# A change to a kernel

A Trainium2 kernel in raw Bass. Each change is traced through the code before it is run; then its result is given, and at the end why.

## The inputs

From the reference program:

~~~python
D_MODEL = 1024
BATCH = 1
SEQ = 256
DEPTH = 1
DEC_BATCH = 1
DEC_SEQ = 1024
PAST_LEN = 128
N_ATT_HEADS = 16
N_KV_GROUPS = 4
ATT_HEAD_DIM = D_MODEL // N_ATT_HEADS
ATT_WIDTH = N_ATT_HEADS * ATT_HEAD_DIM
KV_WIDTH = N_KV_GROUPS * ATT_HEAD_DIM
WINDOW = 128
BLOCK = 128
N_MLSTM_HEADS = 4
MLSTM_WIDTH = D_MODEL
MLSTM_HEAD_DIM = MLSTM_WIDTH // N_MLSTM_HEADS
CHUNK = 128
FORGET_BIAS = 3.0
D_FF = 2816
CONV_WIDTH = 3
EPS = 1e-6
SPLIT_SIZES = (ATT_WIDTH, KV_WIDTH, KV_WIDTH,
               MLSTM_WIDTH, MLSTM_WIDTH, MLSTM_WIDTH, MLSTM_WIDTH,
               2 * N_MLSTM_HEADS, 2 * N_MLSTM_HEADS, 2 * D_MODEL)
IN_WIDTH = int(sum(SPLIT_SIZES))
SPLIT_POINTS = tuple(int(c) for c in np.cumsum(SPLIT_SIZES)[:-1])
kernel_name = "hybrid_bidir_mlstm_swa_encoder"
F32 = jnp.float32
_drawn_inputs = setup_inputs
def setup_inputs(seed: int = 0) -> dict:
    key = jax.random.key(seed)
    ks = jax.random.split(key, 20)
    nrm = lambda k, shape, s: jax.random.normal(k, shape, F32) * s
    gain = lambda k, n: 1.0 + nrm(k, (DEPTH, n), 0.05)
    return {
        "x_prompt": nrm(ks[0], (BATCH, SEQ, D_MODEL), 1.0),
        "x_sample": nrm(ks[1], (DEC_BATCH, DEC_SEQ, D_MODEL), 1.0),
        "pre_mix_norm": gain(ks[2], D_MODEL),
        "w_in": nrm(ks[3], (DEPTH, D_MODEL, IN_WIDTH), D_MODEL ** -0.5),
        "b_in": nrm(ks[4], (DEPTH, IN_WIDTH), 0.02),
        "attn_sink": nrm(ks[5], (DEPTH, N_ATT_HEADS), 0.5),
        "mlstm_norm": gain(ks[6], MLSTM_WIDTH),
        "w_att_branch": nrm(ks[7], (DEPTH, ATT_WIDTH, D_MODEL), ATT_WIDTH ** -0.5),
        "w_mlstm_branch": nrm(ks[8], (DEPTH, MLSTM_WIDTH, D_MODEL), MLSTM_WIDTH ** -0.5),
        "w_out": nrm(ks[9], (DEPTH, D_MODEL, D_MODEL), D_MODEL ** -0.5),
        "post_mix_norm": gain(ks[10], D_MODEL),
        "pre_ffn_norm": gain(ks[11], D_MODEL),
        "w_ffn_up": nrm(ks[12], (DEPTH, D_MODEL, 2 * D_FF), D_MODEL ** -0.5),
        "ffn_conv_w": nrm(ks[13], (DEPTH, CONV_WIDTH, D_FF), CONV_WIDTH ** -0.5),
        "ffn_conv_b": nrm(ks[14], (DEPTH, D_FF), 0.02),
        "w_ffn_down": nrm(ks[15], (DEPTH, D_FF, D_MODEL), D_FF ** -0.5),
        "post_ffn_norm": gain(ks[16], D_MODEL),
    }
def setup_inputs(seed=0):
    import zlib
    import numpy as np
    out = dict(_drawn_inputs(seed))
    spreads = {}
    factors = {'attn_sink': 7.523, 'ffn_conv_b': 4.97}
    for name, (base, spread) in spreads.items():
        noise = np.random.default_rng([zlib.crc32(name.encode()), seed]).standard_normal(out[name].shape)
        drawn = base * np.exp(spread * noise) if base else spread * noise
        out[name] = __import__('jax').numpy.asarray(drawn.astype(out[name].dtype))
    for name, factor in factors.items():
        out[name] = (out[name] * factor).astype(out[name].dtype)
    return out
~~~

## The kernel

This version passes the check below. Parts that the changes do not touch are left out, as marked.

~~~python
import numpy as np
import concourse.bass as bass
from concourse import mybir
F32 = mybir.dt.float32
F32R = mybir.dt.float32r
ALU = mybir.AluOpType
ACT = mybir.ActivationFunctionType
AX = mybir.AxisListType
P = 128
D = 1024
KT = D // P
SEQ_A, SEQ_B = 256, 1024
# ... lines 13 to 30 left out
M_UNITS, A_UNITS = 8, 7
U_B = 1 + HEADS * (M_UNITS + A_UNITS)
# ... lines 33 to 41 left out
A_TAKE = [0, 1, 3, 4, 6]
# ... lines 43 to 56 left out
def m_unit(h, k):
    return 1 + (M_UNITS + A_UNITS) * h + k
def a_unit(h, k):
    return 1 + (M_UNITS + A_UNITS) * h + M_UNITS + k
# ... lines 61 to 65 left out
SLOTS = 5
def unit_tables():
    last = [("if", 0, 2)]
    for h in range(HEADS):
        last += [("M", h, 3 * k + 2 if k < 4 else 21) for k in range(M_UNITS)]
# ... lines 71 to 80 left out
    last = {}
# ... lines 82 to 86 left out
        last[bank] = (eng, count[eng])
    return out, count
GROUPS, GROUP_COUNT = group_tables()
def lin(f, h):
    if isinstance(h, int):
        return f(h)
    a, b = f(0), f(1)
    assert f(2) == 2 * b - a
    return h * (b - a) + a if b != a else a
def build(nc, w, xt, cols, bvo, sink, outs):
# ... lines 97 to 110 left out
    unit_h = at("unit_h", 0, [P, SLOTS, KT, P], F32R)
    unit_l = at("unit_l", 20480, [P, SLOTS, KT, P], F32R)
    unit_raw = at("unit_raw", 20480, [P, SLOTS, KT, P])
# ... lines 114 to 200 left out
    s_unit = [sem(f"unit_landed{k}") for k in range(SLOTS)]
# ... lines 202 to 314 left out
    def bank_free(eng, key_of, h):
        who = GROUPS[key_of(h if isinstance(h, int) else 1)][4]
# ... lines 317 to 348 left out
    with ctx_block as block:
        @block.sync
        def _(sp):
# ... lines 352 to 354 left out
            def load(unit_of, h):
                n1 = unit_of(1 if not isinstance(h, int) else h)
                slot = n1 % SLOTS
                if n1 >= SLOTS:
                    sp.wait_ge(d_done, lin(lambda k: GROUPS[LAST_GROUP[unit_of(k) - SLOTS]][0] + 1, h))
                sp.dma_start(unit_raw[:, slot], w[bass.ds(lin(unit_of, h), 1)]
                             .rearrange("o p (k c) -> (o p) k c", c=P)).then_inc(s_unit[slot], 16)
# ... lines 362 to 372 left out
            def m_loads(h, gates_h):
                for k in range(M_UNITS):
                    load(lambda hh, k=k: m_unit(hh + 1, k), h)
# ... lines 376 to 382 left out
            def a_loads(h):
                for k in range(A_UNITS):
                    load(lambda hh, k=k: a_unit(hh, k), h)
# ... lines 386 to 389 left out
            m_first = [lambda k=k: load(lambda hh: m_unit(0, k), 0) for k in range(M_UNITS)]
# ... lines 391 to 405 left out
            for k in range(5, M_UNITS):
# ... lines 407 to 426 left out
            def load_b(p, i=None, step=0):
                src = w[dram_unit(p):dram_unit(p) + 1] if i is None else w[bass.ds(i * step + dram_unit(p), 1)]
# ... lines 429 to 431 left out
                sp.wait_ge(s_split, done if i is None else i * step + done)
# ... lines 433 to 479 left out
            with sp.Fori(0, KT // 2) as i:
                for g in range(6):
                    s, (a, b) = g // 3, ACH[g % 3]
                    sp.wait_ge(b_mix, i * 6 + (3 * KT + g - 1))
                    for n, src in enumerate((gs[bass.ds(i * 4 + s, 1), :, a:b], mb_d[bass.ds(i * 2 + s, 1), :, a:b])):
                        sp.dma_start(g_ld[:, g % 2, n, 0:b - a], src.rearrange("o p t -> (o p) t")
                                     ).then_inc(s_gl[g % 2], 16)
                    if g % 3 == 2:
                        load_b(B_AB + 5 + s, i, 2)
            sp.wait_ge(b_done, 6 * KT)
            sp.dma_start(xr[0][:], xt[:, :, 0:WIN].rearrange("k p t -> p k t")).then_inc(s_xr, 16)
            for p in range(B_AB + 13, B_UP[0] + 2):
                load_b(p)
            def store_x1(g):
                sp.wait_ge(n_x1, KT * (g + 1))
                sp.dma_start(x1_d[g].rearrange("k p t -> p k t"), x1[g][:]).then_inc(s_x1, 16)
            store_x1(0)
            for p in range(B_UP[0] + 2, B_UP[0] + 6):
                load_b(p)
            sp.wait_ge(n_h2, KT)
            sp.wait_ge(s_x1, 16)
            sp.dma_start(xr[1][:], xt[:, :, T - WIN:T].rearrange("k p t -> p k t")).then_inc(s_xr, 16)
            load_many(B_UP[0] + 6, B_UP[0] + 24)
            store_x1(1)
            load_many(B_UP[0] + 24, B_UP[0] + 30)
            sp.wait_ge(n_h2, 2 * KT)
            sp.dma_start(h2_d.rearrange("k p t -> p k t"), xr[1][:]).then_inc(s_h2, 16)
            load_many(B_UP[0] + 30, B_DOWN[0])
            for p in range(B_DOWN[0], B_DOWN[0] + 6):
                load_b(p)
            sp.wait_ge(s_used, used(B_DOWN[0] - 1))
            sp.wait_ge(s_h2, 16)
            sp.dma_start(h2_raw[:], h2_d.rearrange("k p t -> p k t")).then_inc(s_h2r, 16)
            load_many(B_DOWN[0] + 6, B_DOWN[0] + 24)
            for p in range(B_UP[1], B_UP[1] + 6):
                load_b(p)
            sp.wait_ge(s_used, used(B_UP[1] - 1))
            for s in range(2):
                sp.wait_ge(s_ys[s], 16 * KT // 2)
            sp.dma_start(yo[0][:], yo_d.rearrange("k p t -> p k t")).then_inc(s_fo, 16)
            sp.dma_start(xo[0][:], x1_d[0, :, :, 0:HALF].rearrange("k p t -> p k t")).then_inc(s_fo, 16)
            load_many(B_UP[1] + 6, B_UP[1] + 26)
            sp.wait_ge(e_y, KT)
            sp.dma_start(outs[:, :, 0:HALF].rearrange("k p t -> p k t"), yo[0][:]).then_inc(s_out, 16)
            load_many(B_UP[1] + 26, B_DOWN[1])
            for p in range(B_DOWN[1], B_DOWN[1] + 6):
                load_b(p)
            sp.wait_ge(s_used, used(B_DOWN[1] - 1))
            sp.wait_ge(s_x1, 32)
            sp.dma_start(xo[1][:], x1_d[1, :, :, 2:WIN].rearrange("k p t -> p k t")).then_inc(s_fo, 16)
            load_many(B_DOWN[1] + 6, B_END)
            for k in range(KT):
                if k in POOL_ADDS:
                    sp.wait_ge(e_yp, POOL_ADDS.index(k) + 1)
                else:
                    sp.wait_ge(e_y, KT + k + 1 - sum(n < k for n in POOL_ADDS))
                sp.dma_start(outs[k, :, HALF:T], yo[1][:, k, :]).then_inc(s_out, 16)
            sp.wait_ge(s_out, 16 * (KT + 1))
        @block.gpsimd
        def _(pool):
            nc.gpsimd.memset(ident[:], 0.0)
            nc.gpsimd.memset(mask[:], 0.0)
            nc.gpsimd.memset(one_col, 1.0)
            nc.gpsimd.iota(absrel[:], pattern=[[1, 3 * P]], base=-P, channel_multiplier=-1,
                           allow_small_or_imprecise_dtypes=True)
            pool.drain()
            nc.gpsimd.affine_select(out=ident[:], in_=ident[:], compare_op=ALU.not_equal, fill=1.0, base=0,
                                    pattern=[[-1, P]], channel_multiplier=1)
            nc.gpsimd.affine_select(out=mask[:, 0], in_=mask[:, 0], compare_op=ALU.is_ge, fill=-BIG, base=0,
                                    pattern=[[1, P]], channel_multiplier=-1)
            nc.gpsimd.affine_select(out=mask[:, 1], in_=mask[:, 1], compare_op=ALU.is_ge, fill=-BIG, base=0,
                                    pattern=[[-1, P]], channel_multiplier=1).then_inc(s_cstp, 1)
            def split(slot, rslot):
                for k in range(0, KT, 2):
                    nc.gpsimd.tensor_tensor(ring_h[:, k:k + 2, slot * P:(slot + 1) * P], raw[:, rslot, k:k + 2],
                                            one_col.unsqueeze(2).to_broadcast([P, 2, P]), ALU.mult)
                pool.drain()
                for k in range(0, KT, 2):
                    last = nc.gpsimd.tensor_tensor(ring_l[:, k:k + 2, slot * P:(slot + 1) * P], raw[:, rslot, k:k + 2],
                                                   ring_h[:, k:k + 2, slot * P:(slot + 1) * P].bitcast(F32),
# ... lines 560 to 578 stand in the diff
                last.then_inc(s_split, 1)
            take(lambda k: 0, 0)
            a, b = CHUNKS[0]
            for k in range(1, KT, 2):
                pool.wait_ge(s_xh, k + 1)
                nc.gpsimd.tensor_tensor(ht_l[:, k, a:b], xs[:, k, a:b], ht_h[:, k, a:b].bitcast(F32),
                                        ALU.subtract).then_inc(s_htp, 1)
            for n in range(1, 1 + M_UNITS):
                take_low(n)
            def mask_rows(i, h):
                pool.wait_ge(m_bw[i % 2], lin(lambda k: 16 * (5 * k + i // 2 + 1), h))
                nc.gpsimd.tensor_tensor(bw[:, i % 2, :, 0], bw[:, i % 2, :, 0], mask[:], ALU.add).then_inc(m_um, 1)
            def scale_queries(i, h):
                if i > 1:
                    pool.wait_ge(m_nd, lin(lambda k: NB * k + i, h))
                for d in range(2):
                    if not fresh(d, i):
                        c = chunk_of(d, i)
                        last = nc.gpsimd.tensor_tensor(qw[:, d], mq_t[:, :, c * P:(c + 1) * P],
                                                       bw[:, i % 2, d, 1].unsqueeze(1).to_broadcast([P, 2, P]),
                                                       ALU.mult)
                last.then_inc(m_q, 1)
            def scale_keys(i, h):
                if i < NB // 2:
                    pool.wait_ge(m_ev, lin(lambda k: NB // 2 * k + i + 1, h))
                for d in range(2):
                    if i and updates_to(d, i - 1):
                        pool.wait_ge(m_cu[d], lin(lambda k: 8 * k + updates_to(d, i - 1), h))
                for d in range(2):
                    if updates(d, i):
                        c = chunk_of(d, i)
                        last = nc.gpsimd.tensor_tensor(wk[:, d].rearrange("p (e t) -> p e t", e=2),
                                                       mk_t[:, :, c * P:(c + 1) * P],
                                                       tcol(3, d, h, c).unsqueeze(2).to_broadcast([P, 2, P]),
                                                       ALU.mult)
                last.then_inc(m_wk, 1)
            def mlstm(h):
                take(lambda k: a_unit(k, 0), h)
                for i in range(2):
                    mask_rows(i, h)
                pool.wait_ge(m_sel, lin(lambda k: k + 1, h))
                scale_keys(0, h)
                take(lambda k: a_unit(k, 1), h)
                for i in range(NB - 1):
                    scale_queries(i + 1, h)
                    if i + 1 < NB - 1:
                        scale_keys(i + 1, h)
                    if i + 2 < NB:
                        mask_rows(i + 2, h)
                    if i in A_TAKE:
                        take(lambda k, u=A_TAKE.index(i) + 2: a_unit(k, u), h)
            for h in range(HEADS - 1):
                mlstm(h)
                for u in range(M_UNITS):
                    take(lambda k, u=u: m_unit(k + 1, u), h)
            mlstm(HEADS - 1)
            pool.wait_ge(d_done, len(GROUPS))
            def take_b(p):
                pool.wait_ge(s_raw[p % 2], 16 * (p // 2 + 1))
                split(p, p % 2)
            for p in range(2):
                take_b(p)
            for k in range(KT - 2):
                pool.wait_ge(b_hi, k + 1)
                nc.gpsimd.tensor_tensor(yl[:, k], ym_raw[:, k], yh[:, k].bitcast(F32), ALU.subtract).then_inc(b_mlo, 1)
            for p in range(2, 4):
                take_b(p)
            with pool.Fori(0, 2 * KT // 4) as i:
                for s in range(4):
                    p = 4 + s
                    pool.wait_ge(s_raw[p % 2], i * 32 + 16 * (p // 2 + 1))
                    pool.wait_ge(b_done, i * 12 + 3 * (s + 1))
                    split(p % 4, p % 2)
            with pool.Fori(0, (B_END - 2 * KT - 4) // 4) as i:
                for s in range(4):
                    p = 2 * KT + 4 + s
                    pool.wait_ge(s_raw[p % 2], i * 32 + 16 * (p // 2 + 1))
                    pool.wait_ge(s_used, i * 4 + s + 1)
                    split(p % 4, p % 2)
            for n, k in enumerate(POOL_ADDS):
# ... lines 659 to 679 left out
        def halves_act(act):
# ... lines 681 to 726 left out
            def up_tile(half, i, s):
                act.wait_ge(s_used, i * 4 + used(B_UP[half] + 2 * s))
                if isinstance(i, int) and i == 0 and s == 0:
# ... lines 730 to 787 left out
        def _(act):
# ... lines 789 to 808 left out
            def unit_hi(n):
                act.wait_ge(s_unit[n % SLOTS], 16 * (n // SLOTS + 1))
                nc.scalar.activation(unit_h[:, n % SLOTS], unit_raw[:, n % SLOTS], ACT.Identity).then_inc(s_wh, 1)
            def evac(key_of, h, dst, bias, scale=1.0, func=ACT.Identity, rows=slice(0, P)):
                key1 = key_of(h if isinstance(h, int) else 1)
# ... lines 814 to 834 left out
            unit_hi(1)
            square_x(1, 0)
            square_x(1, 1)
            unit_hi(2)
# ... lines 839 to 841 left out
            unit_hi(3)
            act.wait_ge(s_cols, 32)
            evac_if(0)
            evac_m(0, 0)
            unit_hi(4)
            x_hi(1)
            for g in (3, 6, 9):
                evac_m(g, 0)
            for k in range(KT):
                square_x(2, k)
            rstd_x(2)
            evac_if(1)
            for g in (1, 4):
                evac_m(g, 0)
            x_hi(2)
            evac_m(7, 0)
            evac_if(2)
            evac_m(2, 0)
            unit_hi(5)
            act.wait_ge(p_abs, 1)
            nc.scalar.activation(r_b[0:36], r_b[0:36], ACT.Exp, scale=-1.0)
            act.drain()
            nc.scalar.activation(r_b[0:36], r_b[0:36], ACT.Ln, bias=1.0).then_inc(p_ln, 1)
            evac_m(5, 0)
            unit_hi(6)
            evac_m(8, 0)
            unit_hi(7)
            evac_m(10, 0)
            unit_hi(8)
            evac_m(11, 0)
            act.wait_ge(p_80, 32)
            nc.scalar.activation(r80[0:80, 1:4], r80[0:80, 1:4], ACT.Exp)
            nc.scalar.activation(decay[:], decay[:], ACT.Exp).then_inc(p_exp, 1)
            act.wait_ge(p_exp, 1)
            act.dma_start(uw_d[:, 1], r80[0:80, 1]).then_inc(p_w, 16)
            def load_rows(i, h, shift=0):
                a, b = [(4 * d + h + shift) * NB + chunk_of(d, i) for d in range(2)]
                act.dma_start(bw[:, i % 2].rearrange("p d q t -> p d (q t)"),
                              uw_d.rearrange("(o n) q t -> o n (q t)", o=1)[:, a:b + 1:b - a]
                              .to_broadcast([P, 2, 2 * P])).then_inc(m_bw[i % 2], 16)
            act.wait_ge(p_w, 16)
            act.wait_ge(p_col, 1)
            for i in range(2):
                load_rows(i, 0)
            def evac_a(g, h):
                a, b = CHUNKS[g % 3]
                u = g // 3
                if u < 4:
                    if g >= 2:
                        act.wait_ge(s_gs[g % 2], lin(lambda k: 16 * (6 * k + g // 2), h))
                    evac(lambda k: ("A", k, g), h, g_st[:, g % 2, 0:b - a],
                         hc[:, HC_G + u:HC_G + u + 1]).then_inc(ev_act, 1)
                elif u < 6:
                    evac(lambda k: ("A", k, g), h, aq_t[:, u - 4, a:b], hc[:, HC_AQ + u - 4:HC_AQ + u - 3]
                         ).then_inc(ev_act, 1)
                else:
                    if g == 18:
                        act.wait_ge(m_nd, lin(lambda k: NB * (k + 1), h))
                    for r in range(2):
                        evac(lambda k: ("A", k, g), h, kk_t[r * HD:(r + 1) * HD, a:b],
                             hc[0:HD, HC_AKV:HC_AKV + 1], rows=slice(0, HD))
                    evac(lambda k: ("A", k, g), h, av_t[HD:P, a:b], hc[HD:P, HC_AKV:HC_AKV + 1],
                         rows=slice(HD, P)).then_inc(ev_act, 1)
            def exponents(i, h):
                act.wait_ge(m_um, lin(lambda k: NB * k + i + 1, h))
                if i >= 2:
                    act.wait_ge(m_nd, lin(lambda k: NB * k + i - 1, h))
                for d in range(2):
                    last = nc.scalar.activation(ex[i % 2][:, side(d, i)], bw[:, i % 2, d, 0], ACT.Exp,
                                                bias=tcol(0, d, h, chunk_of(d, i)))
                last.then_inc(m_x, 1)
            def keep_scores(i, h):
                act.wait_ge(m_sc, lin(lambda k: NB // 2 * k + i + 1, h))
                nc.scalar.activation(s_sv[:, i], ps[:, 2, 0:2 * P].rearrange("p (c t) -> p c t", c=2), ACT.Copy)
                nc.scalar.activation(mk_t.rearrange("p e (c t) -> p c e t", t=P)[:, i:NB - i:NB - 1 - 2 * i],
                                     ps[:, 7, :].rearrange("p (c e t) -> p c e t", c=2, e=2),
                                     ACT.Copy).then_inc(m_ev, 1)
            def output_gate(i, h):
                o = o_ld[i % 2]
                act.wait_ge(m_ol[i % 2], lin(lambda k: 32 * o_loads(i, k), h))
                nc.scalar.activation(o[:], o[:], ACT.Exp, scale=-1.0)
                act.drain()
                nc.scalar.activation(o[:], o[:], ACT.Identity, bias=one_col).then_inc(m_ze, 1)
            def mlstm(h, dense):
# ... lines 926 to 931 stand in the diff
                for i in range(NB):
                    if 1 <= i < NB - 1:
                        exponents(i + 1, h)
                    if 5 <= i + 1 < NB:
                        output_gate(i + 1, h)
                    if i > 5:
                        finish_y(i - 1, h)
                    if i + 1 < NB // 2 and len(A_STEP[i]) < 2:
                        keep_scores(i + 1, h)
                    evac_a(A_STEP[i][0], h)
                    if i + 2 < NB:
                        load_rows(i + 2, h)
                    if i + 1 < NB // 2 and len(A_STEP[i]) == 2:
                        keep_scores(i + 1, h)
                    for g in A_STEP[i][1:]:
                        evac_a(g, h)
                    if i >= 5:
# ... lines 949 to 957 stand in the diff
                finish_y(NB - 1, h)
            def load_o(i, h):
                if i > 6:
                    act.wait_ge(m_ss, lin(lambda k: 5 * k + i - 6, h))
                for s in range(2):
                    act.wait_ge(s_os[s], lin(lambda k: 16 * 5 * (k + 1), h))
                for d in range(2):
                    act.dma_start(o_ld[i % 2][:, d, :], zo[bass.ds(h, 1), chunk_of(d, i)]
                                  .rearrange("o p t -> (o p) t")).then_inc(m_ol[i % 2], 16)
            def rstd(i, h):
                act.wait_ge(m_ss, lin(lambda k: 5 * k + i - 4, h))
                nc.scalar.activation(small[:, 8:10], small[:, gsum(i):gsum(i) + 2], ACT.Ln, bias=eps_col, scale=1.0 / DH)
                act.drain()
                nc.scalar.activation(small[:, 10:12], small[:, 8:10], ACT.Exp, scale=-0.5)
                act.drain()
                for d in range(2):
                    c = chunk_of(d, i)
                    last = nc.scalar.activation(h_acc[:, c], h_acc[:, c], ACT.Copy, scale=small[:, 10 + d:11 + d])
                last.then_inc(m_yn, 1)
            def finish_y(i, h):
                act.wait_ge(m_y, lin(lambda k: 5 * k + i - 4, h))
                if i > 5:
                    act.wait_ge(s_ym, lin(lambda k: 32 * (5 * k + i - 5), h))
                for dt in range(2):
                    last = nc.scalar.activation(y_st[:, dt], ps[:, 7, 256 * dt:256 * dt + 256]
                                                .rearrange("p (c t) -> p c t", c=2), ACT.Copy,
                                                scale=hc[:, HC_MLN + dt:HC_MLN + dt + 1])
                last.then_inc(m_ye, 1)
                act.wait_ge(m_ye, lin(lambda k: 5 * k + i - 4, h))
                for d in range(2):
                    c = chunk_of(d, i)
                    act.dma_start(ym_d.rearrange("(h e p) t -> h p e t", e=2, p=P)
                                  [bass.ds(h, 1), :, :, c * P:(c + 1) * P].rearrange("o p e t -> (o p) e t"),
                                  y_st[:, :, d, :]).then_inc(s_ym, 16)
            def exps(j, h):
                act.wait_ge(a_m, lin(lambda k: NB * k + j + 1, h))
                kb = kblocks(j)
                a, b = (kb[0] - j + 1) * P, (kb[-1] - j + 2) * P
                for r in range(QPG):
                    nc.scalar.activation(prob[:, r, a:b], prob[:, r, a:b], ACT.Exp, bias=small[:, 20 + r:21 + r],
                                         scale=HD ** -0.5, accum_out=small[:, 24 + r:25 + r])
                nc.scalar.activation(small[:, 32:36], small[:, 28:32], ACT.Exp).then_inc(a_x, 1)
            def evac_pt(j, h):
                act.wait_ge(a_t, lin(lambda k: NB * k + j + 1, h))
                for n in range(len(kblocks(j))):
                    nc.scalar.activation(prob_h[:, n], ps[:, TURN_BANK[n], :], ACT.Identity).then_inc(a_pt, 1)
            def split_keys(h):
                act.drain()
                act.wait_ge(a_avt, lin(lambda k: k + 1, h))
                nc.scalar.activation(kk_h[:], kk_t[:], ACT.Identity).then_inc(a_kh, 1)
            def split_query(j, h):
                if j == 1:
                    act.wait_ge(s_ym, lin(lambda k: 160 * (k + 1), h))
                elif j > 1:
                    act.wait_ge(a_s_done, lin(lambda k: NB * k + j, h))
                for odd in range(2):
                    rows = slice(HD * odd, HD * odd + HD)
                    last = nc.scalar.activation(q_st[j > 0][rows, odd], aq_t[rows, :, j * P:(j + 1) * P], ACT.Identity)
                last.then_inc(a_qh, 1)
            def evac_o(j, h):
                act.wait_ge(a_v, lin(lambda k: NB * k + j + 1, h))
                if j > 0:
                    act.wait_ge(s_ya, lin(lambda k: 16 * (NB * k + j), h))
                nc.scalar.activation(ya_st[:], ps[HD:P, 5, :].rearrange("p (r t) -> p r t", r=QPG),
                                     ACT.Copy).then_inc(a_oc, 1)
            def store_o(j, h):
                act.wait_ge(a_o, lin(lambda k: NB * k + j + 1, h))
                act.dma_start(ya_d.rearrange("(h r p) t -> h p r t", r=QPG, p=HD)
                              [bass.ds(h, 1), :, :, j * P:(j + 1) * P].rearrange("o p r t -> (o p) r t"),
                              ya_st[:]).then_inc(s_ya, 16)
            def gate_tanh(n):
                a, b = CHUNKS[n % 3]
                act.wait_ge(s_gw[n % 3], 16 * (n // 3 + 1))
                nc.scalar.activation(gw[:, a:b], gw[:, a:b], ACT.Tanh, scale=0.5).then_inc(b_gt, 1)
            def ym_hi(*tiles):
                for k in tiles:
                    act.wait_ge(s_ymr[k], 16)
                    nc.scalar.activation(yh[:, k], ym_raw[:, k], ACT.Identity).then_inc(b_hi, 1)
            def attend(h, dense):
                if dense:
                    evac_m(1, h, 1)
                split_query(1, h)
                if dense:
# ... lines 1041 to 1048 stand in the diff
                for j in range(NB):
                    evac_pt(j, h)
                    if not dense and j == 1:
                        ym_hi(6, 7)
                    if j > 0:
                        store_o(j - 1, h)
                    if j + 2 < NB:
                        split_query(j + 2, h)
                    if j + 1 < NB:
                        exps(j + 1, h)
                    if dense and j == NB - 2:
                        act.wait_ge(a_s_done, lin(lambda k: NB * (k + 1), h))
                        for i in range(2):
                            load_rows(i, h, 1)
                    if not dense and j == 0:
                        ym_hi(2, 3, 4)
                    for g in M_BESIDE[j]:
                        if dense and g < 12:
                            evac_m(g, h, 1)
# ... lines 1068 to 1073 stand in the diff
                store_o(NB - 1, h)
                if not dense:
                    for n in range(2 * NB - 2, 3 * KT):
                        gate_tanh(n)
                for s in range(2):
                    act.wait_ge(s_gs[s], lin(lambda k: 16 * 6 * (k + 1), h))
                act.wait_ge(s_ym, lin(lambda k: 160 * (k + 1), h))
            for h in range(HEADS - 1):
                mlstm(h, True)
                attend(h, True)
            mlstm(HEADS - 1, False)
            attend(HEADS - 1, False)
            halves_act(act)
        @block.vector
        def _(dve):
            V = nc.vector
            V.memset(ones0[:], 1.0)
            V.memset(eps_col, EPS).then_inc(s_cst, 1)
            for r in range(16):
                V.memset(slope8[:, r:r + 1], -(2.0 ** (-8.0 * (r + 1) / 16)) * HD ** 0.5)
            dve.wait_ge(s_cstp, 1)
            V.scalar_tensor_tensor(absrel[:], absrel[:], -1.0, absrel[:], ALU.mult, ALU.max)
            dve.drain()
            V.tensor_scalar(y_st.rearrange("p a b t -> p (a b t)")[:, 0:3 * P], absrel[:], float(P), BIG, ALU.is_gt, ALU.mult)
            dve.drain()
            V.tensor_tensor(absrel[:], absrel[:], y_st.rearrange("p a b t -> p (a b t)")[:, 0:3 * P], ALU.max)
            dve.wait_ge(s_cols, 32)
            V.tensor_scalar(colt[:, C_MK:C_MK + 8], colt[:, C_MK:C_MK + 8], DH ** -0.5, None, ALU.mult)
            dve.drain()
            V.tensor_copy(hc[:, HC_MQ:HC_MQ + 2], colt[:, C_MQ:C_MQ + 2])
            V.tensor_copy(hc[:, HC_MK:HC_MK + 2], colt[:, C_MK:C_MK + 2]).then_inc(a_sel, 1)
            for c, (a, b) in enumerate(CHUNKS):
                dve.wait_ge(s_rs, c + 1)
                for k in range(KT + 1):
                    if k < KT:
                        V.scalar_tensor_tensor(xs[:, k, a:b], xs[:, k, a:b], colt[:, C_PRE + k:C_PRE + k + 1],
                                               ps[:, 2 + c, 0:b - a], ALU.mult, ALU.mult).then_inc(s_xn, 1)
                    if k and (c or k % 2):
                        dve.wait_ge(s_xh, c * KT + k)
                        V.tensor_tensor(ht_l[:, k - 1, a:b], xs[:, k - 1, a:b], ht_h[:, k - 1, a:b].bitcast(F32),
                                        ALU.subtract).then_inc(s_htd, 1)
            dve.wait_ge(s_htp, KT // 2)
            dve.drain()
            V.memset(v_tok[:, :, DH:DH + 1], 1.0)
            V.memset(r_li[0:36], 0.0)
            V.memset(r_f[0:36], 0.0)
            V.memset(r_m[0:36], 0.0)
            V.memset(r_mp[0:36], 0.0)
            dve.drain()
            V.memset(r_rst[0:36], 1.0).then_inc(p_z, 1)
            dve.drain()
            V.memset(r_rst[0:4].rearrange("p (c t) -> p c t", t=P)[:, :, 0:1], 0.0)
            V.memset(r_rst[32:36].rearrange("p (c t) -> p c t", t=P)[:, :, P - 1:P], 0.0)
            dve.wait_ge(p_in, 64)
            V.tensor_scalar(r_f[0:36], r_f[0:36], FORGET_BIAS, None, ALU.add)
            dve.drain()
            V.scalar_tensor_tensor(r_b[0:36], r_f[0:36], -1.0, r_f[0:36], ALU.mult, ALU.max).then_inc(p_abs, 1)
            dve.wait_ge(p_ln, 1)
            V.scalar_tensor_tensor(r_f[0:36], r_f[0:36], 0.0, r_b[0:36], ALU.min, ALU.subtract)
            dve.drain()
            V.tensor_tensor_scan(r_b[0:4], r_rst[0:4], r_f[0:4], 0.0, ALU.mult, ALU.add)
            V.tensor_tensor_scan(r_b[32:36][:, ::-1], r_rst[32:36][:, ::-1], r_f[32:36][:, ::-1], 0.0,
                                 ALU.mult, ALU.add)
            for a, b in ((0, SEQ_A), (SEQ_A, T)):
                V.tensor_tensor_scan(r_m[0:4, a:b], r_f[0:4, a:b], r_li[0:4, a:b], 0.0, ALU.add, ALU.max)
                V.tensor_tensor_scan(r_m[32:36, a:b][:, ::-1], r_f[32:36, a:b][:, ::-1],
                                     r_li[32:36, a:b][:, ::-1], 0.0, ALU.add, ALU.max)
            dve.drain()
            mch = r_m[:, :].rearrange("p (c t) -> p c t", t=P)
            for lo, hi in ((0, NB_A), (NB_A, NB)):
                V.tensor_copy(r_mp[0:4, lo + 1:hi].unsqueeze(2), mch[0:4, lo:hi - 1, P - 1:P])
                V.tensor_copy(r_mp[32:36, lo:hi - 1].unsqueeze(2), mch[32:36, lo + 1:hi, 0:1])
            V.tensor_tensor(r_u[0:36], r_b[0:36], r_m[0:36], ALU.subtract)
            V.tensor_tensor(r_li[0:36], r_li[0:36], r_b[0:36], ALU.subtract)
            dve.drain()
            uch = r_u[:, :].rearrange("p (c t) -> p c t", t=P)
            ulast = small[:, 40:50]
            V.tensor_copy(ulast[0:36].unsqueeze(2), uch[0:36, :, P - 1:P])
            dve.drain()
            V.tensor_copy(ulast[32:36].unsqueeze(2), uch[32:36, :, 0:1])
# ... lines 1154 to 1184 left out
            def state(d, i, h):
# ... lines 1186 to 1193 left out
                else:
                    last = V.scalar_tensor_tensor(
# ... lines 1196 to 1198 left out
            def normalise_h(i, h):
# ... lines 1200 to 1207 left out
                for d in range(2):
# ... lines 1209 to 1211 left out
                    else:
                        last = V.scalar_tensor_tensor(h_acc[:, ch[d]], ps[:, 3 + d, 0:DH], small[:, 2 + d:3 + d],
# ... lines 1214 to 1218 left out
            def gated(i, h):
# ... lines 1220 to 1225 left out
                for d in range(2):
                    last = V.scalar_tensor_tensor(o[:, d], h_acc[:, ch[d]], 1.0, h_acc[:, ch[d]],
                                                  ALU.mult, ALU.mult, accum_out=small[:, gsum(i) + d:gsum(i) + d + 1])
                last.then_inc(m_ss, 1)
            def mlstm(h, dense):
# ... lines 1231 to 1237 left out
                if dense:
# ... lines 1239 to 1291 left out
            def split_values(h):
                dve.wait_ge(a_avt, lin(lambda k: k + 1, h))
                for n, blocks in enumerate((6, NB - 6)):
# ... lines 1295 to 1297 left out
                    last = V.tensor_tensor(v_hl[n][:, :, 1], src, v_hl[n][:, :, 0].bitcast(F32), ALU.subtract)
                last.then_inc(a_av, 1)
            def split_query(j, h):
                dve.wait_ge(a_qh, lin(lambda k: NB * k + j + 1, h))
                for odd in range(2):
                    rows, other = slice(HD * odd, HD * odd + HD), slice(HD - HD * odd, P - HD * odd)
                    last = V.tensor_tensor(q_st[j > 0][other, odd], aq_t[rows, :, j * P:(j + 1) * P],
                                           q_st[j > 0][rows, odd].bitcast(F32), ALU.subtract)
                last.then_inc(a_ql, 1)
            def split_probs(j, h):
# ... lines 1308 to 1310 left out
                for n in range(len(kblocks(j))):
                    dve.wait_ge(a_pt, lin(lambda k: tiles_before(NB) * k + tiles_before(j) + n + 1, h))
                    last = V.tensor_tensor(prob_l[:, n], ps[:, TURN_BANK[n], :], prob_h[:, n].bitcast(F32),
                                           ALU.subtract)
# ... lines 1315 to 1319 left out
            def attend(h, dense):
# ... lines 1321 to 1323 left out
                V.tensor_tensor(kk_l[:], kk_t[:], kk_h[:].bitcast(F32), ALU.subtract).then_inc(a_kl, 1)
# ... lines 1325 to 1330 left out
                for j in range(NB):
# ... lines 1332 to 1337 left out
                    vo = [g - 12 for g in M_BESIDE[j] if dense and g >= 12]
                    for blk in vo[:1]:
                        evac_vo(blk, h, 1)
                    if not dense and j == 1:
                        for k in range(KT - 2, KT):
                            dve.wait_ge(b_hi, k + 1)
                            V.tensor_tensor(yl[:, k], ym_raw[:, k], yh[:, k].bitcast(F32), ALU.subtract
# ... lines 1345 to 1349 left out
                    if not dense and j >= 1:
# ... lines 1351 to 1353 left out
                if not dense:
# ... lines 1355 to 1362 left out
            for k in range(KT):
                dve.wait_ge(b_hi, KT + k + 1)
                V.tensor_tensor(yl[:, k], ya_raw[:, YA_AT[k]], yh[:, k].bitcast(F32), ALU.subtract).then_inc(b_alo, 1)
            dve.drain()
            with dve.Fori(0, KT // 2) as i:
                for g in range(6):
# ... lines 1369 to 1381 left out
                    V.scalar_tensor_tensor(lo, ga, 0.5, hi.bitcast(F32), ALU.mult, ALU.subtract)
# ... lines 1383 to 1406 left out
            def h2_lo(g, k):
                dve.wait_ge(n_hh, g * KT + k + 1)
                V.tensor_tensor(h2_l[:, k], h2_raw[:, k], h2_h[:, k].bitcast(F32), ALU.subtract).then_inc(n_hl, 1)
# ... lines 1410 to 1424 left out
            def up_tile(half, i, s, f_hi, f_lo):
# ... lines 1426 to 1430 left out
                if isinstance(i, int):
# ... lines 1432 to 1440 left out
                for a, b, o in segments:
                    last = V.scalar_tensor_tensor(cv[:, a:b], a_s[:, o + 2:o + 2 + b - a], col(2), cv[:, a:b],
# ... lines 1443 to 1451 left out
                V.tensor_tensor(f_lo, fs[:], f_hi.bitcast(F32), ALU.subtract).then_inc(c_fl, 1)
# ... lines 1453 to 1518 left out
        def _(pe):
            mm = nc.tensor.matmul
            def in_unit(n):
                return (lambda k: unit_h[:, n % SLOTS, k]), (lambda k: unit_l[:, n % SLOTS, k])
            def dense(out_ap, slot, rhs, kts=KT, k_first=0, first=True, last=True, before=None):
                hi, lo = rhs
                for k in range(kts):
                    if before is not None:
                        before(k)
                    if isinstance(slot, int):
                        wh = ring_h[:, k, slot * P:(slot + 1) * P]
                        wl = ring_l[:, k, slot * P:(slot + 1) * P]
                    else:
                        wh, wl = slot[0](k), slot[1](k)
# ... lines 1533 to 1543 left out
            def unit_group(kind, u, c, h, shift=0, before=None):
                g = 3 * u + c
                bank = GROUPS[(kind, h + shift, g)][1]
                unit = a_unit if kind == "A" else m_unit
                n1 = unit((1 if not isinstance(h, int) else h) + shift, u)
# ... lines 1549 to 1552 left out
                dense(ps[:, bank, 0:b - a], in_unit(n1),
                      (lambda k: ht_h[:, k, a:b], lambda k: ht_l[:, k, a:b]), before=before).then_inc(d_done, 1)
            def vo_group(blk, h, shift=0):
                g = 12 + blk
                if blk == 0:
                    pe.wait_ge(s_split, lin(lambda k: m_unit(k + shift, 7) + 1, h))
# ... lines 1559 to 1561 left out
                for k in range(KT):
                    mm(ps[:, bank, :], ht_h[:, k, t], unit_h[:, 0:4, k], start=k == 0, stop=False)
                    mm(ps[:, bank, :], ht_h[:, k, t], unit_l[:, 0:4, k], start=False, stop=False)
                    ins = mm(ps[:, bank, :], ht_l[:, k, t], unit_h[:, 0:4, k], start=False, stop=k == KT - 1)
# ... lines 1566 to 1571 left out
            def if_group(c):
# ... lines 1573 to 1581 left out
                dense(ps[:, GROUPS[("if", 0, c)][1], 0:b - a], in_unit(0),
# ... lines 1583 to 1733 left out
            def branch_m(n):
# ... lines 1735 to 1746 left out
                dense(ps[:, n % 2, 0:b - a], u % 4, (lambda k: yh[:, k, a:b], lambda k: yl[:, k, a:b]),
# ... lines 1748 to 1775 left out
            with pe.Fori(0, KT // 4) as i:
                for g in range(12):
# ... lines 1778 to 1782 left out
                    dense(ps[:, g % 6, 0:b - a], u, (lambda k: yh[:, k, a:b], lambda k: yl[:, k, a:b]),
                          before=before).then_inc(b_done, 1)
            def two_chunks(bank0, slot, hi, lo, chunks, **kw):
                for c, (a, b) in enumerate(chunks):
                    ins = dense(ps[:, bank0 + c, 0:b - a], slot, (lambda k: hi(k)[:, a:b], lambda k: lo(k)[:, a:b]),
# ... lines 1788 to 1942 left out
~~~

## The check

Each version is built for the chip and then run in the instruction-level simulator with its race detector on. The run must end, and the outputs must be finite and agree with the reference within bounds. A version can fail by a data race, a semaphore race, a deadlock, NaN or inf, wrong values, a read of memory that it has not written, or a refusal by the build. The simulator fills memory that was never written with NaN and refuses most reads of bytes that still belong to an earlier tile. The race detector takes semaphore waits and drains, with what follows from them, as order. Queue order serves between TensorE's matmuls and transposes, except in the row-tile case below; on another engine it does not order a compute instruction's write after an earlier compute instruction's read, whatever the distance. It also counts as data races, when nothing orders them, two engines on one PSUM bank and 32-partition quadrant, reads included; two matmuls from different row tiles of one tiling mode into one bank and quadrant; and two Pool instructions in which different Q7 cores both read or both write the same 16 partitions, the cores being counted from each operand's start partition. A wait on an engine's compute instruction covers its earlier compute instructions. Most reads of SBUF or PSUM bytes last written under another tensor's name are refused, padding included.

## Change 1, to the kernel above

~~~diff
--- before.py
+++ after.py
@@ -560,19 +560,21 @@
                                                    ALU.subtract)
                 last.then_inc(s_split, 1)
             def take(unit_of, h):
-                slot = unit_of(1 if not isinstance(h, int) else h) % SLOTS
-                pool.wait_ge(s_unit[slot], lin(lambda k: 16 * (unit_of(k) // SLOTS + 1), h))
+                if unit_of(h):
+                    take_low(unit_of(h))
+                    return
+                pool.wait_ge(s_unit[0], 16)
                 for k in range(0, KT, 2):
-                    nc.gpsimd.tensor_tensor(unit_h[:, slot, k:k + 2], unit_raw[:, slot, k:k + 2],
+                    nc.gpsimd.tensor_tensor(unit_h[:, 0, k:k + 2], unit_raw[:, 0, k:k + 2],
                                             one_col.unsqueeze(2).to_broadcast([P, 2, P]), ALU.mult)
                 pool.drain()
                 for k in range(0, KT, 2):
-                    last = nc.gpsimd.tensor_tensor(unit_l[:, slot, k:k + 2], unit_raw[:, slot, k:k + 2],
-                                                   unit_h[:, slot, k:k + 2].bitcast(F32), ALU.subtract)
+                    last = nc.gpsimd.tensor_tensor(unit_l[:, 0, k:k + 2], unit_raw[:, 0, k:k + 2],
+                                                   unit_h[:, 0, k:k + 2].bitcast(F32), ALU.subtract)
                 last.then_inc(s_split, 1)
             def take_low(n):
                 pool.wait_ge(s_wh, n)
-                step = 2 if n < SLOTS else KT
+                step = KT if SLOTS <= n <= M_UNITS else 2
                 for k in range(0, KT, step):
                     last = nc.gpsimd.tensor_tensor(unit_l[:, n % SLOTS, k:k + step], unit_raw[:, n % SLOTS, k:k + step],
                                                    unit_h[:, n % SLOTS, k:k + step].bitcast(F32), ALU.subtract)
@@ -926,6 +928,9 @@
                 act.wait_ge(m_sel, lin(lambda k: k + 1, h))
                 exponents(0, h)
                 keep_scores(0, h)
+                if h == 0:
+                    unit_hi(a_unit(0, 0))
+                unit_hi(a_unit(h, 1))
                 evac_a(0, h)
                 exponents(1, h)
                 evac_a(1, h)
@@ -949,9 +954,14 @@
                         rstd(i, h)
                     if 3 <= i < NB - 2:
                         load_o(i + 2, h)
+                    if i in A_TAKE:
+                        unit_hi(a_unit(h, A_TAKE.index(i) + 2))
+                    if dense and i >= 7:
+                        unit_hi(m_unit(h + 1, i - 7))
                 for g in range(19, 21):
                     evac_a(g, h)
                 if dense:
+                    unit_hi(m_unit(h + 1, 3))
                     evac_m(0, h, 1)
                 split_keys(h)
                 split_query(0, h)
@@ -1041,8 +1051,10 @@
                     evac_m(M_FIRST[0], h, 1)
                 exps(0, h)
                 if dense:
+                    unit_hi(m_unit(h + 1, 4))
                     for g in M_FIRST[1:]:
                         evac_m(g, h, 1)
+                    unit_hi(m_unit(h + 1, 5))
                 if not dense:
                     nc.scalar.preload_act_table_set("exp_and_others")
                     ym_hi(0, 1)
@@ -1068,6 +1080,8 @@
                     if not dense and j >= 1:
                         gate_tanh(2 * j - 2)
                         gate_tanh(2 * j - 1)
+                    if dense and j in (1, 3, 5):
+                        unit_hi(m_unit(h + 1, 6) + (j - 1) // 2)
                     evac_o(j, h)
                     if not dense and j == 0:
                         ym_hi(5)
~~~

### Trace

1. The diff, hunk by hunk.
 - Hunk 1, Pool `take`: for a non-zero unit it now calls `take_low(unit_of(h))`. Only unit 0 keeps the two-pass split, on slot 0 of `unit_h`, `unit_l`, `unit_raw` with `s_unit[0]`. `take_low` waits on `s_wh`, and its step becomes `KT` for n in 5..8, else 2.
 - Hunk 2, ScalarE `mlstm` head: after `exponents(0, h)` and `keep_scores(0, h)`, adds `unit_hi(a_unit(0, 0))` when h is 0, then `unit_hi(a_unit(h, 1))`.
 - Hunk 3, ScalarE step loop: adds `unit_hi` for A units 2..6 at i in `A_TAKE`, for M units 0..2 of the next head at i >= 7, and for M unit 3 after the loop.
 - Hunk 4, `attend` head: M units 4 and 5 of the next head.
 - Hunk 5, `attend` loop: at j = 1, 3, 5, `m_unit(h + 1, 6) + 0, 1, 2`.

2. Numbering. `m_unit(h, k)` is 1 + 15h + k and `a_unit(h, k)` is 9 + 15h + k. Unit n uses slot n % 5. The wait `pool.wait_ge(s_wh, n)` needs the nth `unit_hi` to be the one for unit n.
 ScalarE first does units 1..8. In `mlstm(0)` it does 9, 10, then at i = 0, 1, 3, 4, 6 units 11..15, at i = 7, 8, 9 units 16..18, then 19. In `attend(0)` it does 20, 21, then 22, 23, 24. Unit 24 is `a_unit(1, 0)`, so in `mlstm(1)` the `h == 0` branch is skipped and unit 25 follows. The order is contiguous. For the last head, 54 comes from `attend(2)` and 55..60 follow in `mlstm(3)`. The count of `s_wh` equals the unit number throughout.

3. Is `take` legal with its argument? Pool heads are Python ints (`for h in range(HEADS - 1)`), so `if unit_of(h)` is a build-time test. `take(lambda k: 0, 0)` gives 0 and falls to the slot 0 code. Its wait of 16 equals the old `16 * (0 // 5 + 1)`. That closes.

4. Can `unit_hi(n)` overwrite `unit_h` while TensorE still reads unit n - 5? It waits `s_unit[n % SLOTS]` for `16 * (n // SLOTS + 1)`. For n = 9 that is slot 4, value 32. The DMA that raises it was issued after `sp.wait_ge(d_done, ...)` on the last group of unit 4. The Trainium skill's DMA page says a full multiple of 16 means all data has landed, and the DMA itself follows the matmuls' completion. The write is ordered.

5. Can Pool's in-place write of `unit_l` over `unit_raw` pass ScalarE's read? Both sit at byte 20480. `take_low(n)` waits for `s_wh` >= n, which `unit_hi(n)` raises on its completed activation. Its subtract reads each raw range in the instruction that overwrites it; with step 2 the pieces are k = 0, 2, 4, 6 and disjoint. TensorE's wait on `s_split` follows Pool, hence ScalarE too. No race here.

6. Who runs first at the start of `mlstm(0)`? Pool's printed program after `take_low` for n = 1..8 is:
 `take(lambda k: a_unit(k, 0), h)`
 `for i in range(2): mask_rows(i, h)`
 `pool.wait_ge(m_sel, ...)`, `scale_keys(0, h)`, `take(lambda k: a_unit(k, 1), h)`.
 With h = 0 the first line is now `take_low(9)`, whose first act is `pool.wait_ge(s_wh, 9)`.
 Before the change it waited on `s_unit[4]` >= 32, a DMA count, with no ScalarE instruction from `mlstm(0)` in the way.

7. Where does the ninth `s_wh` come from? The printed calls before ScalarE's `mlstm(0)` are `unit_hi(1)` to `unit_hi(8)`, eight increments. Three lines between `unit_hi(2)` and `unit_hi(3)` are left out, as are those before `unit_hi`. Could they hold another? An extra increment would let `take_low(n)` through before its own hi part exists, breaking the one-to-one count of step 2; the added calls also take up exactly at unit 9. So the ninth is `unit_hi(a_unit(0, 0))` of hunk 2.

8. What stands before that call on ScalarE? The hunk reads:
 `act.wait_ge(m_sel, ...)`
 `exponents(0, h)`
 `keep_scores(0, h)`
 `if h == 0: unit_hi(a_unit(0, 0))`.
 `exponents(0, 0)` begins with `act.wait_ge(m_um, lin(lambda k: NB * k + i + 1, h))`, which is `m_um` >= 1. The printed increment of `m_um` is in `mask_rows`: `...mask[:], ALU.add).then_inc(m_um, 1)`, on Pool. The first `mask_rows(0, 0)` stands after `take_low(9)`.

9. The cycle, with values. Pool holds at `s_wh` >= 9 with `s_wh` at 8. It has not issued `mask_rows(0, 0)`, so `m_um` is 0. ScalarE holds at `m_um` >= 1, so it never issues `unit_hi(9)`, and `s_wh` stays 8. Each queue issues in its own order, so neither can step past its wait. Could an early DMA free one of them? The `load_rows(0, 0)` that `mask_rows` needs is already issued by ScalarE before `mlstm(0)`, and unit 9's load raises only `s_unit[4]`; neither raises `s_wh` or `m_um`. Nothing breaks the cycle.

10. Do later heads share it? In `attend(0)` at j = 5, `unit_hi(24)` comes before `mlstm(1)`, so `take_low(24)` needs nothing from behind `exponents(0, 1)`. That head start is sound. For `a_unit(h, 1)`, Pool's take comes after both `mask_rows` and `scale_keys(0, h)`, so `exponents(0, h)` is not behind it. The cycle belongs to the first head only.

11. The remaining places. At i = 4 unit 14 needs A group 2, at i = 6 unit 15 needs unit 10's groups, and the next head's units likewise need earlier groups done. Inside one step, Pool runs `mask_rows(i + 2, h)` before its `take`, and ScalarE runs `load_rows(i + 2, h)` before its `unit_hi`, so that pair does not cross. `A_STEP`, `M_BESIDE`, `M_FIRST` and the SP stores between loads are left out, so the finer evacuation schedule cannot be traced. It is reached only after step 9's point.

12. Weighing. Slot reuse, the in-place low split and the `s_wh` count all close. The fault is the crossed order between Pool's `take_low(9)` before `mask_rows(0, 0)` and ScalarE's `exponents(0, 0)` before `unit_hi(9)`. It holds on every schedule and arises at the first head, before any output is stored. No race or wrong value was found ahead of it. The forecast is a deadlock between Pool and ScalarE.

Verdict before the run: it deadlocks (chance of passing: 3 in 100).

### Result

The version deadlocked.

~~~text
DeadlockException: Deadlock detected!
simulate(): machine quiescent with 23 timeline(s) still parked — deadlock:
  core 0 I-1104: parked on SemWait { wait: SyncWait { sync_type: semaphore, id: 122, ant_name: Some("unit_hi_by_scalar"), wait_mode: sem_ge_imm, wait_value: Some(9), wait_reg: None }, receive_overhead_ns: 35 }
  core 0 I-2079: parked on SemWait { wait: SyncWait { sync_type: semaphore, id: 146, ant_name: Some("m_rows_masked"), wait_mode: sem_ge_imm, wait_value: Some(1), wait_reg: None }, receive_overhead_ns: 8 }
[cut]
~~~

## Trying a fix

Steps 8 and 9 found it: "unit_hi_by_scalar" at 9 is Pool's `take_low(9)`, "m_rows_masked" at 1 is `exponents(0, 0)`. The rest is cut. A repair must issue `unit_hi(9)` before ScalarE's first wait in `mlstm(0)`; only head 0 needs it.

~~~diff
--- before.py
+++ after.py
@@ -926,9 +926,9 @@
                 nc.scalar.activation(o[:], o[:], ACT.Identity, bias=one_col).then_inc(m_ze, 1)
             def mlstm(h, dense):
+                if h == 0:
+                    unit_hi(a_unit(0, 0))
                 act.wait_ge(m_sel, lin(lambda k: k + 1, h))
                 exponents(0, h)
                 keep_scores(0, h)
-                if h == 0:
-                    unit_hi(a_unit(0, 0))
                 unit_hi(a_unit(h, 1))
                 evac_a(0, h)
~~~

`unit_hi(9)` now waits only for the load of unit 9. Before change 1 Pool waited for that same load ahead of `mask_rows(0, 0)`, so the load cannot need `exponents(0, 0)`. The count of `s_wh` keeps its order. The remaining risk is a later crossing that this deadlock hid: the `unit_hi` calls in the step loop and in `attend` wait for loads whose matmul groups follow left-out tables such as `M_FIRST` and `M_BESIDE`. Chance of passing: 77 in 100.

The patched version passed the check.

The run confirms that `unit_hi(9)` at the head of `mlstm(0)` ends the cycle; no chip run was made. The patch cures the fault and keeps the whole change. The cause's "must issue `unit_hi(9)` before ScalarE's first wait" asks too much: that wait is on `m_sel`, which ScalarE had passed when it parked in `exponents(0, 0)`. A place between the two would also serve.

## Why change 1 failed

The deciding rule is that neither queue can pass its own unmet wait: the Trainium skill's page on PSUM calls the queues of ScalarE and GpSimdE strict FIFO. Before the change Pool's wait ahead of `mask_rows(0, 0)` was on `s_unit[4]`, a DMA count with no ScalarE instruction from `mlstm(0)` behind it. The cycle lies in the semaphores themselves, and the Trainium skill's page on debugging hangs names an unsatisfiable set of semaphore waits as a cause of hangs, so a chip would hang too.

The trace in hindsight. The forecast was right, and step 9 decided it; steps 6 to 8 supplied the two issue orders. Step 7 had to argue over left-out lines that no extra `unit_hi` stands there; the message, with a wait for 9 still parked, settles that. Step 8 did not trace who raises `m_sel`, but the wait parked on `m_rows_masked` shows that ScalarE got past it. Step 11 left the later order of evacuations open, since `A_STEP`, `M_BESIDE` and `M_FIRST` are not printed. The patched version, with that order unchanged, passed, so no deadlock showed there.

To carry over. When an engine's work is changed so that it waits on another engine's increment, write out both queues, at the first trip and at a later one. Check that the new increment stands before every wait that the waiting engine satisfies, itself or through other engines, only after its new wait.
